# FoX value path: values and transposed probabilities kept in plain fp32, with layout, loads and output matmuls of the prompt attention reworked

A Trainium2 kernel in Tile, reviewed for correctness before it was run.

## The reference

~~~python
import jax, jax.numpy as jnp
from jax import lax
import numpy as np
D_MODEL = 1024
BATCH = 1
SEQ = 1024
DEPTH = 1
DEC_BATCH = 8
DEC_SEQ = 8
PAST_LEN = 2048
PAGE_SIZE = 128
FOX_HEADS = 8
FOX_HEAD_DIM = 64
GLA_HEADS = 4
GLA_KEY_DIM = 64
GLA_VAL_DIM = 128
GLA_GATE_RANK = 16
GLA_GATE_TAU = 16.0
GLA_CHUNK = 64
Q_BLOCK = 128
FFN_DIM = 2752
NORM_EPS = 1e-6
PROJ_SIZES = (
    FOX_HEADS * FOX_HEAD_DIM,
    FOX_HEADS * FOX_HEAD_DIM,
    FOX_HEADS * FOX_HEAD_DIM,
    FOX_HEADS,
    GLA_HEADS * GLA_KEY_DIM,
    GLA_HEADS * GLA_KEY_DIM,
    GLA_HEADS * GLA_VAL_DIM,
    GLA_HEADS * GLA_VAL_DIM,
    GLA_GATE_RANK,
)
PROJ_WIDTH = sum(PROJ_SIZES)
MIX_WIDTH = FOX_HEADS * FOX_HEAD_DIM + GLA_HEADS * GLA_VAL_DIM
kernel_name = 'fox_gla_parallel_heads_macaron_step'
def rmsnorm(x, g):
    x32 = x.astype(jnp.float32)
    y = x32 * lax.rsqrt(jnp.mean(x32 * x32, axis=-1, keepdims=True) + NORM_EPS)
    return (y * g.astype(jnp.float32)).astype(x.dtype)
def swiglu(x, w_gu, w_down):
    gate, up = jnp.split(x @ w_gu, 2, axis=-1)
    return (jax.nn.silu(gate) * up) @ w_down
def macaron_half(x, g_pre, w_gu, w_down, g_post):
    return x + 0.5 * rmsnorm(swiglu(rmsnorm(x, g_pre), w_gu, w_down), g_post)
def project(u, w_in, b_f, w_a2, b_a):
    B, T, _ = u.shape
    z = u @ w_in
    offs = np.cumsum(PROJ_SIZES)[:-1].tolist()
    fq, fk, fv, ff, gq, gk, gv, gg, ga = jnp.split(z, offs, axis=-1)
    fq = fq.reshape(B, T, FOX_HEADS, FOX_HEAD_DIM)
    fk = fk.reshape(B, T, FOX_HEADS, FOX_HEAD_DIM)
    fv = fv.reshape(B, T, FOX_HEADS, FOX_HEAD_DIM)
    logf = jax.nn.log_sigmoid((ff + b_f).astype(jnp.float32))
    gq = gq.astype(jnp.float32).reshape(B, T, GLA_HEADS, GLA_KEY_DIM) * (GLA_KEY_DIM ** -0.5)
    gk = gk.astype(jnp.float32).reshape(B, T, GLA_HEADS, GLA_KEY_DIM)
    gv = gv.astype(jnp.float32).reshape(B, T, GLA_HEADS, GLA_VAL_DIM)
    gg = gg.reshape(B, T, GLA_HEADS, GLA_VAL_DIM)
    log_a = jax.nn.log_sigmoid((ga @ w_a2 + b_a).astype(jnp.float32)) / GLA_GATE_TAU
    log_a = log_a.reshape(B, T, GLA_HEADS, GLA_KEY_DIM)
    return fq, fk, fv, logf, gq, gk, gv, gg, log_a
def merge(fox_o, gla_o, gla_g, g_gla, w_o):
    B, T = fox_o.shape[:2]
    gla_o = rmsnorm(gla_o, g_gla).astype(fox_o.dtype) * jax.nn.silu(gla_g)
    mix = jnp.concatenate([fox_o.reshape(B, T, -1), gla_o.reshape(B, T, -1)], axis=-1)
    return mix @ w_o
def fox_prompt(q, k, v, logf):
    B, T, H, D = q.shape
    c = jnp.swapaxes(jnp.cumsum(logf, axis=1), 1, 2)
    k_pos = jnp.arange(T)
    scale = D ** -0.5
    def block(i):
        start = i * Q_BLOCK
        qb = lax.dynamic_slice_in_dim(q, start, Q_BLOCK, axis=1)
        cb = lax.dynamic_slice_in_dim(c, start, Q_BLOCK, axis=2)
        s = (jnp.einsum('bqhd,bkhd->bhqk', qb, k).astype(jnp.float32) * scale
             + cb[..., :, None] - c[..., None, :])
        mask = (start + jnp.arange(Q_BLOCK))[:, None] >= k_pos[None, :]
        p = jax.nn.softmax(jnp.where(mask, s, -jnp.inf), axis=-1).astype(v.dtype)
        return jnp.einsum('bhqk,bkhd->bqhd', p, v)
    o = lax.map(block, jnp.arange(T // Q_BLOCK))
    return jnp.moveaxis(o, 0, 1).reshape(B, T, H, D)
def fox_sample(q, k, v, logf, pool_k, pool_v, pool_logf, page_table):
    DB, S, H, D = q.shape
    P = page_table.shape[1] * PAGE_SIZE
    pk = pool_k[page_table].reshape(DB, P, H, D)
    pv = pool_v[page_table].reshape(DB, P, H, D)
    plf = pool_logf[page_table].reshape(DB, P, H).astype(jnp.float32)
    rev = lax.cumsum(plf, axis=1, reverse=True)
    after = jnp.concatenate([rev[:, 1:], jnp.zeros_like(rev[:, :1])], axis=1)
    cn = jnp.swapaxes(jnp.cumsum(logf, axis=1), 1, 2)
    scale = D ** -0.5
    s_past = (jnp.einsum('bqhd,bkhd->bhqk', q, pk).astype(jnp.float32) * scale
              + cn[..., :, None] + jnp.swapaxes(after, 1, 2)[:, :, None, :])
    s_new = (jnp.einsum('bqhd,bkhd->bhqk', q, k).astype(jnp.float32) * scale
             + cn[..., :, None] - cn[..., None, :])
    causal = jnp.tril(jnp.ones((S, S), dtype=bool))
    s_new = jnp.where(causal, s_new, -jnp.inf)
    p = jax.nn.softmax(jnp.concatenate([s_past, s_new], axis=-1), axis=-1).astype(v.dtype)
    return (jnp.einsum('bhqk,bkhd->bqhd', p[..., :P], pv)
            + jnp.einsum('bhqk,bkhd->bqhd', p[..., P:], v))
def gla_chunk(q, k, v, log_a, s0):
    L = q.shape[1]
    b = jnp.cumsum(log_a, axis=1)
    o_inter = jnp.einsum('blhk,bhkv->blhv', q * jnp.exp(b), s0)
    causal = jnp.tril(jnp.ones((L, L), dtype=bool))
    diff = b[:, :, None] - b[:, None, :]
    decay = jnp.exp(jnp.where(causal[None, :, :, None, None], diff, -jnp.inf))
    attn = jnp.einsum('bthk,bshk,btshk->bhts', q, k, decay)
    o_intra = jnp.einsum('bhts,bshv->bthv', attn, v)
    b_last = b[:, -1]
    k_dec = k * jnp.exp(b_last[:, None] - b)
    s_new = jnp.exp(b_last)[..., None] * s0 + jnp.einsum('blhk,blhv->bhkv', k_dec, v)
    return o_inter + o_intra, s_new
def gla_prompt(q, k, v, log_a):
    B, T, H, K = q.shape
    nc = T // GLA_CHUNK
    def to_chunks(a):
        return jnp.moveaxis(a.reshape((B, nc, GLA_CHUNK) + a.shape[2:]), 1, 0)
    def step(s, xs):
        o, s_new = gla_chunk(xs[0], xs[1], xs[2], xs[3], s)
        return s_new, o
    s0 = jnp.zeros((B, H, K, GLA_VAL_DIM), jnp.float32)
    s_fin, o = lax.scan(step, s0, (to_chunks(q), to_chunks(k), to_chunks(v), to_chunks(log_a)))
    return jnp.moveaxis(o, 0, 1).reshape(B, T, H, GLA_VAL_DIM), s_fin
def setup_inputs(seed: int = 0) -> dict:
    key = jax.random.key(seed)
    ks = jax.random.split(key, 32)
    n_pages = PAST_LEN // PAGE_SIZE
    used = DEC_BATCH * n_pages
    n_pool = used + max(1, used // 4)
    def w(k, shape, fan_in):
        return jax.random.normal(k, (DEPTH,) + shape, jnp.float32) * (fan_in ** -0.5)
    def gain(k, n):
        return 1.0 + 0.05 * jax.random.normal(k, (DEPTH, n), jnp.float32)
    x_prompt = jax.random.normal(ks[0], (BATCH, SEQ, D_MODEL), jnp.float32)
    x_sample = jax.random.normal(ks[1], (DEC_BATCH, DEC_SEQ, D_MODEL), jnp.float32)
    cache_k = jax.random.normal(ks[2], (DEPTH, n_pool, PAGE_SIZE, FOX_HEADS, FOX_HEAD_DIM), jnp.float32)
    cache_v = jax.random.normal(ks[3], (DEPTH, n_pool, PAGE_SIZE, FOX_HEADS, FOX_HEAD_DIM), jnp.float32)
    logf_logit = float(np.log(PAST_LEN)) + 2.0 + 0.5 * jax.random.normal(
        ks[4], (DEPTH, n_pool, PAGE_SIZE, FOX_HEADS), jnp.float32)
    cache_logf = jax.nn.log_sigmoid(logf_logit)
    state_gla = 0.5 * jax.random.normal(ks[5], (DEPTH, DEC_BATCH, GLA_HEADS, GLA_KEY_DIM, GLA_VAL_DIM), jnp.float32)
    page_table = jax.random.permutation(ks[6], n_pool)[:used].reshape(DEC_BATCH, n_pages).astype(jnp.int32)
    return {
        'x_prompt': x_prompt,
        'x_sample': x_sample,
        'cache_k': cache_k,
        'cache_v': cache_v,
        'cache_logf': cache_logf,
        'state_gla': state_gla,
        'page_table': page_table,
        'ffn1_norm_pre': gain(ks[7], D_MODEL),
        'ffn1_w_gu': w(ks[8], (D_MODEL, 2 * FFN_DIM), D_MODEL),
        'ffn1_w_down': w(ks[9], (FFN_DIM, D_MODEL), FFN_DIM),
        'ffn1_norm_post': gain(ks[10], D_MODEL),
        'mix_norm_pre': gain(ks[11], D_MODEL),
        'w_in': w(ks[12], (D_MODEL, PROJ_WIDTH), D_MODEL),
        'b_forget': jax.random.uniform(ks[13], (DEPTH, FOX_HEADS), jnp.float32, 1.0, 5.0),
        'w_gate_up': w(ks[14], (GLA_GATE_RANK, GLA_HEADS * GLA_KEY_DIM), GLA_GATE_RANK),
        'b_gate': 0.1 * jax.random.normal(ks[15], (DEPTH, GLA_HEADS * GLA_KEY_DIM), jnp.float32),
        'gla_norm': gain(ks[16], GLA_VAL_DIM),
        'w_out': w(ks[17], (MIX_WIDTH, D_MODEL), MIX_WIDTH),
        'mix_norm_post': gain(ks[18], D_MODEL),
        'ffn2_norm_pre': gain(ks[19], D_MODEL),
        'ffn2_w_gu': w(ks[20], (D_MODEL, 2 * FFN_DIM), D_MODEL),
        'ffn2_w_down': w(ks[21], (FFN_DIM, D_MODEL), FFN_DIM),
        'ffn2_norm_post': gain(ks[22], D_MODEL),
    }
def reference(x_prompt, x_sample, cache_k, cache_v, cache_logf, state_gla, page_table,
              ffn1_norm_pre, ffn1_w_gu, ffn1_w_down, ffn1_norm_post,
              mix_norm_pre, w_in, b_forget, w_gate_up, b_gate, gla_norm, w_out, mix_norm_post,
              ffn2_norm_pre, ffn2_w_gu, ffn2_w_down, ffn2_norm_post):
    hp = x_prompt
    hs = x_sample
    kp_l, vp_l, fp_l, sp_l = [], [], [], []
    ks_l, vs_l, fs_l, ss_l = [], [], [], []
    for l in range(DEPTH):
        hp = macaron_half(hp, ffn1_norm_pre[l], ffn1_w_gu[l], ffn1_w_down[l], ffn1_norm_post[l])
        fq, fk, fv, lf, gq, gk, gv, gg, la = project(rmsnorm(hp, mix_norm_pre[l]), w_in[l],
                                                     b_forget[l], w_gate_up[l], b_gate[l])
        fo = fox_prompt(fq, fk, fv, lf)
        go, s_p = gla_prompt(gq, gk, gv, la)
        hp = hp + rmsnorm(merge(fo, go, gg, gla_norm[l], w_out[l]), mix_norm_post[l])
        hp = macaron_half(hp, ffn2_norm_pre[l], ffn2_w_gu[l], ffn2_w_down[l], ffn2_norm_post[l])
        kp_l.append(fk.astype(cache_k.dtype))
        vp_l.append(fv.astype(cache_v.dtype))
        fp_l.append(lf.astype(cache_logf.dtype))
        sp_l.append(s_p.astype(state_gla.dtype))
        hs = macaron_half(hs, ffn1_norm_pre[l], ffn1_w_gu[l], ffn1_w_down[l], ffn1_norm_post[l])
        fq, fk, fv, lf, gq, gk, gv, gg, la = project(rmsnorm(hs, mix_norm_pre[l]), w_in[l],
                                                     b_forget[l], w_gate_up[l], b_gate[l])
        fo = fox_sample(fq, fk, fv, lf, cache_k[l], cache_v[l], cache_logf[l], page_table)
        go, s_s = gla_chunk(gq, gk, gv, la, state_gla[l].astype(jnp.float32))
        hs = hs + rmsnorm(merge(fo, go, gg, gla_norm[l], w_out[l]), mix_norm_post[l])
        hs = macaron_half(hs, ffn2_norm_pre[l], ffn2_w_gu[l], ffn2_w_down[l], ffn2_norm_post[l])
        ks_l.append(fk.astype(cache_k.dtype))
        vs_l.append(fv.astype(cache_v.dtype))
        fs_l.append(lf.astype(cache_logf.dtype))
        ss_l.append(s_s.astype(state_gla.dtype))
    new_k_prompt = jnp.stack(kp_l, 0)
    new_v_prompt = jnp.stack(vp_l, 0)
    new_logf_prompt = jnp.stack(fp_l, 0)
    new_gla_prompt = jnp.stack(sp_l, 0)
    new_k_sample = jnp.stack(ks_l, 0)
    new_v_sample = jnp.stack(vs_l, 0)
    new_logf_sample = jnp.stack(fs_l, 0)
    new_gla_sample = jnp.stack(ss_l, 0)
    return (hp, hs, new_k_prompt, new_v_prompt, new_logf_prompt, new_gla_prompt,
            new_k_sample, new_v_sample, new_logf_sample, new_gla_sample)
_drawn_inputs = setup_inputs
def setup_inputs(seed=0):
    import zlib
    import numpy as np
    out = dict(_drawn_inputs(seed))
    spreads = {}
    factors = {'cache_logf': 8.0, 'ffn2_norm_post': 3.575}
    for name, (base, spread) in spreads.items():
        noise = np.random.default_rng([zlib.crc32(name.encode()), seed]).standard_normal(out[name].shape)
        drawn = base * np.exp(spread * noise) if base else spread * noise
        out[name] = __import__('jax').numpy.asarray(drawn.astype(out[name].dtype))
    for name, factor in factors.items():
        out[name] = (out[name] * factor).astype(out[name].dtype)
    return out
~~~

## The kernel before

This version passed the check below.

Parts that the change does not touch are left out, as marked.

~~~python
from contextlib import ExitStack
import numpy as np
import concourse.bass as bass
import concourse.tile as tile
from concourse import mybir
from concourse.masks import make_identity
F32 = mybir.dt.float32
F32R = mybir.dt.float32r
I32 = mybir.dt.int32
U8 = mybir.dt.uint8
AF = mybir.ActivationFunctionType
ALU = mybir.AluOpType
AX = mybir.AxisListType
PSUM = bass.MemoryType.PSUM
DRAM = bass.MemoryType.DRAM
P = 128
D = 1024
KB = 8
TP = 1024
TS = 64
T = TP + TS
HALF = 512
H1N = T - HALF
CH = [(0, 256), (256, 256), (512, 256), (768, 320)]
NHB = 22
HB_TAIL = 0
GROUPS = [[0, 1], [2, 3, 4, 5], [6, 7, 8, 9], [10, 11, 12, 13], [14, 15, 16, 17], [18, 19], [20, 21]]
EPS = 1e-6
NW = 3
NRAWW = 2
NSUMS = 3
NCW = 320
NMM = 3
STEP = 2.0
DREDUCE = 6.0
DROWS = 2.0
COL = 0.42e-3
# ... lines 38 to 52 left out
class Sums:
# ... lines 54 to 58 left out
    def load(self, s):
        if self.first is self:
# ... lines 61 to 63 left out
            new = lambda tag: self.f.H.tile([P, 2 * h], F32, name=s.uid(tag), tag=tag, bufs=1)
            x, z = new("wx"), self.f.H.tile([P, 2 * h], F32, name=s.uid("wz"), tag="wz", bufs=2)
# ... lines 66 to 77 left out
class Feed:
# ... lines 79 to 83 left out
    def _raw(self):
# ... lines 85 to 89 left out
        t = s.W.tile([P, KB * P], F32, name=s.uid("wr"), tag="wraw", bufs=NRAWW)
# ... lines 91 to 97 left out
    def _split(self):
# ... lines 99 to 105 left out
        if place is None:
            hi = s.W.tile([P, KB * P], F32R, name=s.uid("wh"), tag="whi", bufs=NW)
            lo = s.W.tile([P, KB * P], F32R, name=s.uid("wl"), tag="wlo", bufs=NW)
# ... lines 109 to 133 left out
class Step:
    def __init__(self, ctx, tc, A, O):
        self.ctx, self.tc, self.nc, self.A, self.O = ctx, tc, tc.nc, A, O
        nc = self.nc
        self.const = ctx.enter_context(tc.tile_pool(name="const", bufs=1))
        self.dram = ctx.enter_context(tc.tile_pool(name="dram", bufs=1, space=DRAM))
# ... lines 140 to 147 left out
        self.ident = cp.tile([P, P], F32, name="ident")
        make_identity(nc, self.ident)
        self.ones = cp.tile([P, P], F32, name="ones")
        nc.vector.memset(self.ones, 1.0)
        self.mhalf = cp.tile([P, 4], F32, name="mhalf")
        nc.vector.memset(self.mhalf, -0.5)
        self.gain = cp.tile([P, 6, KB], F32, name="gain")
    def uid(self, s):
        self.n += 1
        return f"{s}_{self.n}"
    def split(self, hi, lo, src):
        self.keep(self.nc.scalar.copy(hi, src))
        self.keep(self.nc.vector.tensor_tensor(out=lo, in0=src, in1=hi.bitcast(F32), op=ALU.subtract))
# ... lines 161 to 198 left out
    def mm(self, n):
        return self.pm.tile([P, 512], F32, name=self.uid("mm"), tag="mm", bufs=self.nmm)[:, :n]
    def bank(self, i, n):
        if i < self.nmm:
            return self.mm(n)
        return self.px.tile([P, 512], F32, name=self.uid("mx"), tag="mx", bufs=1)[:, :n]
# ... lines 205 to 219 left out
    def square(self, yk, k, n, pool, sums):
        nc = self.nc
        if k < 2:
            sums.append(pool.tile([P, self.ncw], F32, name=self.uid("ss"), tag=f"ss{k}", bufs=self.ssb))
        sq = sums[k] if k < 2 else pool.tile([P, self.ncw], F32, name=self.uid("sq"), tag="sq", bufs=2)
# ... lines 225 to 231 left out
    def ptile(self, kind):
        tag, bufs = self.banks[kind]
        return self.ps.tile([P, 512], F32, name=self.uid("n" + kind), tag=tag, bufs=bufs)
# ... lines 235 to 241 left out
    def rms_quick(self, y, n, pool):
# ... lines 243 to 246 left out
        for k in range(KB):
            tag, bufs = [("ss0", self.ssb), ("ss1", self.ssb), ("sq", 2)][k // 3]
            t = pool.tile([P, self.ncw], F32, name=self.uid("sq"), tag=tag, bufs=bufs)[:, :n]
# ... lines 250 to 261 left out
    def rms_col(self, col, m, pool):
        nc = self.nc
        v = pool.tile([P, 4], F32, name=self.uid("nv"), tag="nv", bufs=6)
# ... lines 265 to 271 left out
    def rms_diag(self, vs, pool):
        m = vs.shape[-1]
        dg = pool.tile([P, (self.ncw + P - 1) // P, P], F32, name=self.uid("dg"), tag="dg", bufs=1)
# ... lines 275 to 284 left out
    def norm(self, y, y0, c0, n, pool, post=None, pre=None, v=None, key=None):
# ... lines 286 to 292 left out
        if post:
            gi, res, out = post
            xs = []
            def fetch():
                k = 2 * len(xs)
                if k < KB:
                    xs.append(pool.tile([P, 2, self.ncw], F32, name=self.uid("x"), tag="x", bufs=self.xb))
# ... lines 300 to 341 left out
    def ffn(self, w_gu, w_dn, f):
# ... lines 343 to 345 left out
        def make(g):
            hid.clear()
            for hb in g:
                hid[hb] = [f.H.tile([P, f.n], F32R, name=self.uid(t), tag=t, bufs=4) for t in ("hh", "hl")]
        def gated(t, src, x):
            if f.tanh:
                nc.scalar.activation(out=t, in_=src, func=AF.Tanh, scale=0.5)
# ... lines 353 to 360 left out
        def sg(hb):
            sgs[hb] = f.H.tile([P, f.n], F32, name=self.uid("sg"), tag="sg", bufs=2)
# ... lines 363 to 376 left out
        def tail(w, c0, n):
# ... lines 378 to 381 left out
            def evac():
                x = None
                if f.tanh:
                    x = f.H.tile([P, NCW], F32, name=self.uid("gx"), tag="gx", bufs=1)[64:, :n]
# ... lines 386 to 464 left out
        def seven(z, w, half, b, done):
# ... lines 466 to 469 left out
            ps = self.mm(n) if z.turn or self.nmm > 3 else self.px.tile([P, 512], F32, name=self.uid("mx"), tag="mx", bufs=1)[:, :n]
# ... lines 471 to 483 left out
        def job_seven(g, hb, i, z, w):
# ... lines 485 to 487 left out
            if i == 0:
# ... lines 489 to 491 left out
                z.up = f.H.tile([P, 2 * n], F32, name=self.uid("up"), tag="up", bufs=1)
# ... lines 493 to 510 left out
            elif i == 2:
                def first(ps):
                    add(t[:, a], z.q, ps)
                    if last:
                        silu(a)
                seven(z, w, 0, "b21", first)
                def second(ps):
                    add(up[:, a], z.v, ps)
                    if last:
                        for fn in (mul, high, low):
                            fn(a)
                seven(z, w, 1, "t4", second)
            else:
                def third(ps):
                    add(t[:, b], z.u, ps)
                    if last:
                        for fn in (silu, mul, high, low):
                            fn(b)
# ... lines 529 to 532 left out
        def sevens():
# ... lines 534 to 539 left out
            for nm, out, p, q in (("t1", b11, b12, b11), ("t3", b12, b22, b12), ("t2", b22, b22, b11), ("t4", b21, b21, b22)):
                for h in (slice(0, 2), slice(2, 4)):
                    nc.gpsimd.tensor_tensor(out=out[:, h], in0=p[:, h], in1=q[:, h], op=ALU.subtract)
                    yield 1.0
                    hi, lo = f.operands[nm]
                    self.split(hi[:, h], lo[:, h], out[:, h])
                    yield 1.0
            self.ready.add(("sevens", f.b0))
        def job_down(g, d2, w, chunks, final):
            wt = None
            if HB_TAIL in g:
                wt = f.H.tile([P, 2 * P], F32R, name=self.uid("wt"), tag="wt", bufs=2)
                nc.scalar.copy(wt[:64, :], w[0][:64, :2 * P].bitcast(F32))
                nc.vector.tensor_copy(wt[64:, :], w[1][64:, :2 * P].bitcast(F32))
            for c in chunks:
# ... lines 555 to 571 left out
        for g, chunks, kind in f.plan:
# ... lines 573 to 575 left out
            if kind == "first":
                jobs.append(([gu(0), gu(1), gu(2)], lambda *ws, g=g: job_first(g, ws), 1))
            elif kind == "last":
                up4 = [gu(2 * hb - 1 + i) for hb in g for i in range(2)]
                dn = [[w_dn[d2][:, 2 * P * g[0]:2 * P * (g[-1] + 1)] for d2 in d] for d in ((0, 1), (2, 3))]
# ... lines 581 to 583 left out
            elif kind == "sevens":
                for hb in g:
                    z, first = Part(), None
                    for i in range(4):
                        it = Sums(w_gu[2 * hb - 1], w_gu[2 * hb], f, first)
                        first = first or it
                        jobs.append(([it], lambda w, g=g, hb=hb, i=i, z=z: job_seven(g, hb, i, z, w), 0))
            else:
# ... lines 592 to 594 left out
            fin = kind == "final"
            cs = [c for c in CH if chunks[0][0] <= c[0] < sum(chunks[-1])] if fin and not f.raw else chunks
            ds = []
            if kind == "sevens":
# ... lines 599 to 612 left out
NU = 25
U_FQ, U_FK, U_GATE, U_FV, U_GG, U_GQ, U_GK, U_GV = 0, 4, 8, 9, 13, 17, 19, 21
ORDER0 = [0, 4, 1, 8, 5, 2, 6, 3, 7, 9, 10, 11, 12, 17, 18, 19, 20, 21, 22, 23, 24, 13, 14, 15, 16]
ORDER1 = [8, 0, 4, 1, 5, 2, 6, 3, 7, 17, 18, 19, 20, 9, 10, 11, 12, 21, 22, 23, 24, 13, 14, 15, 16]
NHEAD = 3
NRAW = 8
NAF = 3
AHEAD = 6
LEAD = 6
NB = 8
DGATE = 8.0
DLOGF = 15.0
NPG = 16
class StepA(Step):
    def setup_a(self):
        cp, nc = self.const, self.nc
        dr = self.dram
        self.qs = dr.tile([2, 4, P, T], F32, name="qs")
        self.ks = dr.tile([2, 4, P, T], F32, name="ks")
        self.vs = dr.tile([4, P, 2, KB, P], F32, name="vs")
        self.vss = dr.tile([4, 2, TS, P], F32, name="vss")
        self.augs = dr.tile([8, 2, TP], F32, name="augs")
        self.cns = dr.tile([2, 8, TS], F32, name="cns")
        self.afs = dr.tile([NB, 2, 8, NPG, P], F32, name="afs")
        self.gqs = dr.tile([2, P, T], F32, name="gqs")
        self.gks = dr.tile([2, P, T], F32, name="gks")
        self.gbs = dr.tile([2, P, T], F32, name="gbs")
        self.ggs = dr.tile([4, P, T], F32, name="ggs")
        self.gvs = dr.tile([9, P, 512], F32, name="gvs")
        self.zero = cp.tile([P, 1], F32, name="zero")
        nc.vector.memset(self.zero, 0.0)
        self.gS = cp.tile([P, 2, P], F32, name="gS")
        self.cend = cp.tile([8, 4], F32, name="cend")
    def load_a(self):
        nc, A = self.nc, self.A
        for nm, shape in (("wa2", [P, 256]), ("ba", [P, 2]), ("rst", [P, 256 + TS])):
            t = self.UB.tile(shape, F32, name=nm)
# ... lines 650 to 653 left out
        self.bf = self.UB.tile([40, 1], F32, name="bf")
# ... lines 655 to 658 left out
    def proj_evac(self, u, c0, n, pt):
        nc, O, st = self.nc, self.O, self.st
        npr = min(n, TP - c0)
        cs = slice(c0, c0 + n)
        if U_GG <= u < U_GQ:
            s = st(F32)
            nc.scalar.activation(out=s[:, :n], in_=pt, func=AF.Tanh, scale=0.5)
            nc.vector.scalar_tensor_tensor(out=s[:, :n], in0=s[:, :n], scalar=1.0, in1=pt, op0=ALU.add, op1=ALU.mult)
            nc.sync.dma_start(self.ggs[u - U_GG][:, cs], s[:, :n])
        elif u < U_GATE:
            i = u - U_FQ if u < U_FK else u - U_FK
            dst = self.qs if u < U_FK else self.ks
            hi, lo = st(F32R), st(F32R)
            sc = 0.125 if u < U_FK else 1.0
            nc.scalar.activation(out=hi[:, :n], in_=pt, func=AF.Copy, scale=sc)
# ... lines 674 to 676 left out
            if u >= U_FK:
                s = st(F32)
                nc.scalar.copy(s[:, :n], pt)
                nc.sync.dma_start(O["kT"][i][:, cs], s[:, :n])
        elif u == U_GATE:
            yield from self.gates(c0, n, pt)
        elif U_FV <= u < U_GG or u >= U_GV:
            s = st(F32)
            nc.scalar.copy(s[:, :n], pt)
            yield 3.0
            tp = self.mm(512)
            bl = blocks(c0, n)
            for j, (o, w) in enumerate(bl):
                nc.tensor.transpose(tp[:w, j * P:(j + 1) * P], s[:, o - c0:o - c0 + w], self.ident)
            full = len([1 for o, w in bl if w == P])
            t0 = c0 // P
            src = tp[:TS, full * P:(full + 1) * P] if full < len(bl) else None
            if u >= U_GV:
                i = u - U_GV
                g = st(F32)
                nc.scalar.copy(g[:, :full * P], tp[:, :full * P])
                gr = g[:, :full * P].rearrange("p (t v) -> p t v", v=P)
                nc.sync.dma_start(self.gvs[t0:t0 + full, :, i * P:(i + 1) * P].rearrange("t p v -> p t v"), gr)
                if src is not None:
                    g2 = st(F32)
                    nc.scalar.copy(g2[:TS, :P], src)
                    nc.sync.dma_start(self.gvs[8, :TS, i * P:(i + 1) * P], g2[:TS, :P])
            else:
                i = u - U_FV
                nc.sync.dma_start(O["vT"][i][:, cs], s[:, :n])
                for e in range(2):
                    hl = st(F32R)[:, :full * P].rearrange("p (t s d) -> p t s d", s=2, d=64)
                    self.split(hl[:, :, 0], hl[:, :, 1], tp[:, :full * P].rearrange("p (t e d) -> p t e d", e=2, d=64)[:, :, e])
                    nc.sync.dma_start(self.vs[i, :, e, t0:t0 + full, :], hl.bitcast(F32).rearrange("p t s d -> p t (s d)"))
                if src is not None:
                    h = st(F32R)
                    self.split(h[:TS, :P], h[:TS, P:2 * P], src)
                    nc.sync.dma_start(self.vss[i].rearrange("s t v -> t s v"), h[:TS, :2 * P].bitcast(F32).rearrange("t (s v) -> t s v", s=2))
        else:
            i, dst, sc = (u - U_GQ, self.gqs, 0.125) if u < U_GK else (u - U_GK, self.gks, 1.0)
            s = st(F32)
            nc.scalar.activation(out=s[:, :n], in_=pt, func=AF.Copy, scale=sc)
            nc.sync.dma_start(dst[i][:, cs], s[:, :n])
    def gates(self, c0, n, pt):
        nc, O = self.nc, self.O
        npr = min(n, TP - c0)
        nb = (n + P - 1) // P
        st = lambda: self.st(F32)
        aux = lambda nm: self.ps.tile([P, 512], F32, name=self.uid(nm), tag="aux", bufs=self.naux)
        rs = self.rst[:, 256:]
        gz = st()
        nc.gpsimd.memset(gz[:, :nb * P], 0.0)
        nc.scalar.copy(gz[:40, :n], pt[64:104])
        nc.vector.tensor_tensor(out=gz[:40, :n], in0=gz[:40, :n], in1=pt[:40], op=ALU.add)
        nc.vector.tensor_scalar(gz[32:40, :n], gz[32:40, :n], self.bf[32:40, :], None, op0=ALU.add)
        yield 6.0
        for i in range(2):
# ... lines 734 to 736 left out
            nc.tensor.matmul(z[:, :n], self.wa2[:, i * P:(i + 1) * P], gz[:, :n], start=True, stop=True)
            e, m = st(), st()
            nc.scalar.activation(out=e[:, :n], in_=z[:, :n], func=AF.Abs, bias=self.ba[:, i:i + 1])
            nc.scalar.activation(out=e[:, :n], in_=e[:, :n], func=AF.Exp, scale=-1.0)
# ... lines 741 to 753 left out
        N = 8 * nb
        gs = st()
        x, e, s, s2, p, lf = [gs[:, 32 * i:32 * i + N] for i in range(6)]
        nc.scalar.activation(out=e, in_=ft[:, :N], func=AF.Abs)
# ... lines 758 to 772 left out
        for j, (bo, bw) in enumerate(blocks(0, n)):
            nc.tensor.transpose(lt[:8, j * P:j * P + bw], lf[:bw, 8 * j:8 * j + 8], self.ident[:bw, :bw])
        cs = st()
        c = c0 // 256
        nc.vector.tensor_tensor_scan(out=cs[:8, :npr], data0=self.ones[:8, :1].to_broadcast([8, npr]), data1=lt[:8, :npr],
# ... lines 778 to 780 left out
        if npr < n:
            nc.vector.tensor_tensor_scan(out=cs[:8, npr:n], data0=rs[:8], data1=lt[:8, npr:n], initial=0.0, op0=ALU.mult, op1=ALU.add)
        for s, ah in enumerate((self.st(F32R), self.st(F32R))):
            if s == 0:
                hi = ah
# ... lines 786 to 791 left out
    def past_bias(self, pool, room):
        nc, A = self.nc, self.A
        big = lambda t: t[:, :KB * P].rearrange("p (h t) -> p h t", t=P)
        idx = pool.tile([P, 1], I32, name="idx", bufs=1)
        nc.sync.dma_start(idx, A["pt_col"])
        later = pool.tile([P, P], F32, name="later", bufs=1)
# ... lines 798 to 803 left out
        tot = pool.tile([P, 8], F32, name="tot", bufs=1)
# ... lines 805 to 810 left out
        for h in range(0, 8, 4):
            hi, lo = [self.st(F32R)[:, :4 * P].rearrange("p (h t) -> p h t", t=P) for _ in range(2)]
            self.split(hi, lo, inc[:, h:h + 4])
            for b in range(NB):
                for s, t in ((0, hi), (1, lo)):
                    nc.sync.dma_start(self.afs[b, s, h:h + 4].rearrange("h g t -> g h t"), t[b * NPG:(b + 1) * NPG].bitcast(F32))
    def page(self, g, dst, pool):
        nc = self.nc
        prev = self.page_dmas[-12:][0] if len(self.page_dmas) >= 12 else None
        with ExitStack() as st:
            if prev is not None:
                st.enter_context(self.tc.issue_after(prev.ins))
            rv = nc.sync.value_load(self.pgt[0:1, g:g + 1], min_val=0, max_val=159)
        self.page_dmas.append(nc.sync.dma_start(dst, pool[bass.ds(rv, 1)].rearrange("o p n -> (o p) n")))
    def sample(self, X, ps):
        nc, A = self.nc, self.A
        NK = NPG * P
        cst = lambda nm, shape, dt=F32: X.tile(shape, dt, name=nm, bufs=1)
        tmp = lambda nm, shape, dt: X.tile(shape, dt, name=nm, tag="ob", bufs=2)
        self.mixs = cst("mixs", [P, 4, TS])
        self.pgt = cst("pgt", [1, P], I32)
        nc.sync.dma_start(self.pgt, A["pt_row"])
# ... lines 833 to 837 left out
        q2 = X.tile([P, 2, 4, TS], F32, name="q2", tag="two", bufs=2)
# ... lines 839 to 849 left out
        def fetch(n):
# ... lines 851 to 853 left out
            raws[n] = raw = X.tile([P, 2, 512], F32, name=self.uid("pr"), tag="raw", bufs=NRAW)
# ... lines 855 to 884 left out
        def key_step(n, p, t):
            raw = page_step(n)
            j, hf, s = t // 4, t % 4 // 2, t % 2
            if t == 0:
                S[p] = X.tile([P, NK + TS], F32, name=self.uid("S"), tag="S", bufs=2)
                mx[p] = X.tile([P, 8], F32, name=self.uid("mx"), tag="mx", bufs=2)
            if t % 4 == 0:
                box["sp"] = ps.tile([P, 512], F32, name=self.uid("sp"), tag="S", bufs=2)
# ... lines 893 to 898 left out
        def new_keys(p):
            sp = ps.tile([P, 512], F32, name=self.uid("sp"), tag="S", bufs=2)
            nc.tensor.matmul(sp[:, :TS], sel, cnr, start=True, stop=False)
            for s in range(2):
                for a in range(4):
                    nc.tensor.matmul(sp[32 * a:32 * a + 32, :TS], qz[p % 2][:, a, s, :], kf[:, a, :], start=False, stop=(s == 1))
            total(p, sp, TS, NK, smask[:, p, :], 4)
        def soft(p):
            m, s = mx[p], S[p]
# ... lines 908 to 910 left out
        def turn(p, j):
            if j == 0:
                box["pT"] = X.tile([P, NPG, P], F32, name=self.uid("pT"), tag="pT", bufs=1)
            pT, s = box["pT"], S[p]
            tp = ps.tile([P, 512], F32, name=self.uid("tp"), tag="pt", bufs=1)
            if j < 4:
                for i in range(4):
                    nc.tensor.transpose(tp[:, P * i:P * i + P], s[:, (4 * j + i) * P:(4 * j + i + 1) * P], self.ident)
                nc.scalar.copy(pT[:, 4 * j:4 * j + 4, :].rearrange("p g c -> p (g c)"), tp)
            else:
                nc.tensor.transpose(tp[:TS, :P], s[:, NK:], self.ident)
                nc.vector.tensor_copy(pN[:TS], tp[:TS, :P])
        def value_step(n, p, t):
            raw = page_step(n)
            if t == 0:
                box["po"] = ps.tile([P, 512], F32, name=self.uid("po"), tag="o", bufs=1)
            po, pT = box["po"][:, :2 * P], box["pT"]
            for a in range(4):
                r = slice(32 * a, 32 * a + 32)
                nc.tensor.matmul(po[r], pT[:, t, r], raw[:, :, a * P:(a + 1) * P], start=(t == 0), stop=False)
            if t == NPG - 1:
                for a in range(4):
                    r = slice(32 * a, 32 * a + 32)
                    nc.tensor.matmul(po[r], pN[:, r], vf[:, :, a * P:(a + 1) * P], start=False, stop=True)
                box["ob"] = X.tile([P, 2 * P], F32, name=self.uid("ob"), tag="ob", bufs=2)
                nc.scalar.activation(out=box["ob"], in_=po, func=AF.Copy, scale=mx[p][:, 7:8])
        def out(p):
            ob = box["ob"]
            ot = ps.tile([P, 512], F32, name=self.uid("ot"), tag="pt", bufs=1)
# ... lines 940 to 946 left out
        NP = NB // 2
# ... lines 948 to 960 left out
        for p in range(NP):
# ... lines 962 to 964 left out
            for j in range(5):
                tn = lambda p=p, j=j: turn(p, j)
                piece(*([paged("K", p + 1, ks.pop(0))] if ks and j % 2 == 0 else []), tn)
            for t in range(NPG):
                fs = [paged("V", p, t)]
                if ks:
                    fs.append(paged("K", p + 1, ks.pop(0)))
                    piece(*fs)
                    if not ks:
                        scored(p + 1)
                else:
# ... lines 976 to 978 left out
        for z in afz:
            nc.scalar.copy(z, self.zero[:, :1].to_broadcast([P, 512]))
        for n in range(AHEAD):
            fetch(n)
        queries(0)
        k2 = X.tile([P, 2, 4, TS], F32, name="k2", tag="two", bufs=2)
        for s in range(2):
            nc.sync.dma_start(k2[:, s], self.ks[s, :, :, TP:].rearrange("a p t -> p a t"))
        kf = cst("kf", [P, 4, TS])
        nc.vector.tensor_tensor(out=kf, in0=k2[:, 0], in1=k2[:, 1], op=ALU.add)
        v2 = X.tile([TS, 2, 512], F32, name="v2", tag="v2", bufs=1)
        for s in range(2):
            nc.sync.dma_start(v2[:, s].rearrange("t (a v) -> t a v", v=P), self.vss[:, s].rearrange("a t v -> t a v"))
        vf = cst("vf", [P, 2, 512])
        nc.gpsimd.memset(vf, 0.0)
        for i in range(2):
            nc.vector.tensor_tensor(out=vf[:TS, i], in0=v2[:, 0], in1=v2[:, 1], op=ALU.add)
        pN = cst("pN", [P, P])
        nc.gpsimd.memset(pN, 0.0)
        smask = cst("smask", [P, NB // 2, TS])
        nc.sync.dma_start(smask, A["smask"])
        selr = tmp("selr", [P, P], F32)
        nc.sync.dma_start(selr, A["sel"])
        sel = cst("sel", [P, P], F32R)
        nc.scalar.copy(sel, selr)
        cnr = cst("cnr", [P, TS], F32R)
        nc.scalar.copy(cnr, self.zero[:, :1].to_broadcast([P, TS]))
        for s in range(2):
            nc.sync.dma_start(cnr[16 * s:16 * s + 16].bitcast(F32), self.cns.rearrange("s h t -> (s h) t"))
# ... lines 1008 to 1012 left out
QC = [(0, 256), (256, 256), (512, 256), (768, 256)]
LEV = [64, 32, 16, 8, 4, 2, 1]
RATE0 = 1.1
RATES = 0.6
# ... lines 1017 to 1019 left out
INSERT = 5
XB = 4
GLOAD = 1
GSTEP = 4
GPOOL = 1
GDVE = 4
class StepB(StepA):
    def setup_b(self, B, w):
        nc, A = self.nc, self.A
        cst = lambda nm, shape, dt=F32: B.tile(shape, dt, name=self.uid(nm), tag=nm, bufs=1)
        for nm, shape, dt in (("gnorm", [P, 1], F32), ("bsel", [TS, NB], F32)):
            t = cst(nm, shape, dt)
            nc.sync.dma_start(t, A[nm])
            setattr(self, nm, t)
        nc.vector.tensor_scalar(self.gnorm, self.gnorm, 0.5, None, op0=ALU.mult)
        lm = B.tile([P, 7, P], I32, name=self.uid("lm"), tag="E", bufs=1)
# ... lines 1036 to 1038 left out
        cm = B.tile([P, P], F32, name=self.uid("cm"), tag="kd", bufs=1)
        nc.sync.dma_start(cm, A["cmask"])
        self.cmask = cst("cmaskr", [P, P], F32R)
        nc.scalar.copy(self.cmask, cm)
        self.identr = cst("identr", [P, P], F32R)
        nc.scalar.copy(self.identr, self.ident)
        self.heads = cst("heads", [P, 2])
        nc.gpsimd.memset(self.heads, 0.0)
# ... lines 1047 to 1051 left out
        nc.gpsimd.memset(self.qd, 0.0)
        self.qb = []
        for i in range(2):
            q = cst(f"qb{i}", [P, 256], F32R)
            nc.scalar.copy(q[64:, :], self.zero[64:, :1].to_broadcast([64, 256]))
            nc.scalar.copy(q[64:66, :], self.ones[64:66, :1].to_broadcast([2, 256]))
            self.qb.append(q)
        self.kb = [cst(f"kb{i}", [P, w], F32R) for i in range(2)]
        for k in self.kb:
            nc.gpsimd.tensor_copy(k[64:, :], self.zero[64:, :1].to_broadcast([64, w]))
    def aux(self, nm, *shape):
        return self.ps.tile(list(shape) or [P, 512], F32, name=self.uid(nm), tag="aux", bufs=self.naux)
    def fox_load(self, c, h, B, w):
        nc = self.nc
        q0, nq = QC[c]
        nk = q0 + nq
        r = slice(64 * (h % 2), 64 * (h % 2) + 64)
        ka = B.tile([P, w], F32R, name=self.uid("ka"), tag="ka", bufs=2)
        kb = self.kb[h % 2]
        qa = B.tile([P, 256], F32R, name=self.uid("qa"), tag="qa", bufs=2)
        qb = self.qb[h % 2]
        f = lambda ap: ap.bitcast(F32)
        for s in range(2):
            nc.sync.dma_start(f(qa[64 * s:64 * s + 64, :]), self.qs[0, h // 2][r, q0:q0 + nq])
            nc.sync.dma_start(f(ka[64 * s:64 * s + 64, :nk]), self.ks[s, h // 2][r, :nk])
        nc.sync.dma_start(f(qb[:64, :]), self.qs[1, h // 2][r, q0:q0 + nq])
        nc.sync.dma_start(f(kb[:64, :nk]), self.ks[0, h // 2][r, :nk])
        nc.sync.dma_start(f(kb[64:66, :nk]), self.augs[h, :, :nk])
        v = B.tile([P, w // P, P], F32R, name=self.uid("v"), tag="v", bufs=2)
        nc.sync.dma_start(f(v[:, :nk // P, :]), self.vs[h // 2, :, h % 2, :nk // P, :])
        return ka, kb, qa, qb, v
    def fox_scores(self, c, i, ld, B, w):
        nc = self.nc
        ka, kb, qa, qb, _ = ld
        g = QC[c][0] // P + i
        n = (g + 1) * P
        qs = slice(i * P, i * P + P)
        sp = self.ps.tile([P, w], F32, name=self.uid("s2"), tag="S", bufs=1024 // w)
        p = B.tile([P, w], F32, name=self.uid("p"), tag="p", bufs=self.fp)
        for o in range(0, n, 512):
            m = min(512, n - o)
            end = o + m == n
            nc.tensor.matmul(sp[:, o:o + m], qa[:, qs], ka[:, o:o + m], start=True, stop=False)
            nc.tensor.matmul(sp[:, o:o + m], qb[:, qs], kb[:, o:o + m], start=False, stop=not end)
            if end:
                nc.tensor.matmul(sp[:, g * P:n], self.identr, self.cmask, start=False, stop=True)
        mx = B.tile([P, 4], F32, name=self.uid("fm"), tag="fm", bufs=4)
# ... lines 1099 to 1103 left out
    def fox_turn(self, c, i, k0, p, pT):
        nc = self.nc
        g = QC[c][0] // P + i
        kn = min(4, g + 1 - k0)
        tp = self.ps.tile([P, 512], F32, name=self.uid("tp"), tag="tp", bufs=1)
        for k in range(kn):
            nc.tensor.transpose(tp[:, k * P:(k + 1) * P], p[:, (k0 + k) * P:(k0 + k + 1) * P], self.ident)
        s = slice(i * P, i * P + P)
        self.split(pT[:, 0, k0:k0 + kn, s], pT[:, 1, k0:k0 + kn, s], tp[:, :kn * P].rearrange("p (k t) -> p k t", t=P))
    def fox_out(self, c, h, v, pT, B, put):
        nc = self.nc
        q0 = QC[c][0]
        e = h % 2
        r, x = slice(64 * e, 64 * e + 64), slice(64 - 64 * e, 128 - 64 * e)
        po = self.aux("po")
        last = q0 // P + 1
        for k in range(last + 1):
            s = slice(0, 256) if k < last else slice(P, 256)
            for j in range(2):
                nc.tensor.matmul(po[:, s], v[:, k, :], pT[:, j, k, s], start=(k == 0 and j == 0), stop=(k == last and j == 1))
        t = B.tile([P, 256], F32, name=self.uid("pl"), tag="pl", bufs=1)
        nc.scalar.copy(t[r], po[x, :256])
        nc.vector.tensor_tensor(out=put(r, h // 2, q0), in0=po[r, :256], in1=t[r], op=ALU.add)
    def fox(self, cs, B, put, w, done=None):
        heads = [(c, h) for c in cs for h in range(8)]
        todo = [(k, i) for k in range(len(heads)) for i in range(2)]
        order = list(todo)
        loads, probs, turned = {}, {}, set()
        def issue():
            if not todo:
                return False
            k, i = todo[0]
            j = order.index((k, i))
            if j - self.fp >= 0 and order[j - self.fp] not in turned:
                return False
            del todo[0]
            probs[k, i] = self.fox_scores(*heads[k][:1], i, loads[k], B, w)
            if i == 1 and k + 1 < len(heads):
                loads[k + 1] = self.fox_load(*heads[k + 1], B, w)
            return True
        loads[0] = self.fox_load(*heads[0], B, w)
        yield
        yield
        while issue():
            yield
        for k, (c, h) in enumerate(heads):
            pT = B.tile([P, 2, w // P, 256], F32R, name=self.uid("pT"), tag="pT", bufs=1)
            for i in range(2):
                for k0 in range(0, QC[c][0] // P + i + 1, 4):
                    self.fox_turn(c, i, k0, probs[k, i], pT)
                    yield
                turned.add((k, i))
                while issue():
                    yield
            self.fox_out(c, h, loads[k][4], pT, B, put)
            if done is not None and h % 2:
                done(h // 2, QC[c][0])
            yield
    def gla_prep(self, ti, B):
        nc = self.nc
        smp = ti == 8
        n = TS if smp else P
        t0 = ti * P
        ld = lambda nm, src, a: self._gl(B, nm, src, a, t0, n)
        b, q, k = ld("gb", self.gbs, 2), ld("gq", self.gqs, 2), ld("gk", self.gks, 2)
        v = B.tile([P, 512], F32, name=self.uid("gv"), tag="gv", bufs=2)
        nc.sync.dma_start(v[:n, :], self.gvs[ti, :n, :])
        lev = [4, 2, 1] if smp else LEV
        L = len(lev)
        nbt = NB if smp else 1
        w = n // nbt
        E = B.tile([P, 7, 2, P], F32, name=self.uid("E"), tag="E", bufs=1)
        gt = lambda nm, shape=(P, 2, P), bufs=1: B.tile(list(shape), F32, name=self.uid(nm), tag=nm, bufs=bufs)
# ... lines 1177 to 1209 left out
    def gla_mid(self, ti, B):
        nc = self.nc
        smp = ti == 8
        n = TS if smp else P
        lev = [4, 2, 1] if smp else LEV
        L = len(lev)
        b, q, k, v, E, kd, eb = self.tile_in[ti]
        gt = lambda nm, shape=(P, 2, P), bufs=1: B.tile(list(shape), F32, name=self.uid(nm), tag=nm, bufs=bufs)
        at = gt("at", (P, 4, P))
        at_ = at[:n, :, :n]
        kq = gt("kn", (P, 2, P))
        nc.vector.tensor_tensor(out=kq[:, :, :n], in0=k, in1=q, op=ALU.mult)
        pd = self.aux("pd", P, 8)
# ... lines 1223 to 1226 left out
        for a in range(2):
            nc.tensor.transpose(pk[:n, a, :], kd[:, a, :n], self.ident)
        kn = gt("kn", (P, 2, P))
        nc.scalar.copy(kn[:n], pk[:n])
        yield
        qe = self.qe
# ... lines 1233 to 1238 left out
        for l0 in range(0, L, 2):
# ... lines 1240 to 1248 left out
            yield
        self.tile_in[ti] = (v, at, kn, el)
    def gla_post(self, ti, put, B):
        nc, A = self.nc, self.A
        smp = ti == 8
        n = TS if smp else P
        nbt = NB if smp else 1
        v, at, kn, el = self.tile_in.pop(ti)
        qe = self.qe
        gt = lambda nm, shape=(P, 2, P), bufs=1: B.tile(list(shape), F32, name=self.uid(nm), tag=nm, bufs=bufs)
        po = self.aux("go", P, 4, P)
        inter = ti > 0
        for h in range(4):
            nc.tensor.matmul(po[:, h, :n], v[:n, h * P:(h + 1) * P], at[:n, 2 * (h % 2) + h // 2, :n], start=(h == 0), stop=(h == 3 and not inter))
        for a in range(2 if inter else 0):
            hs = slice(2 * a, 2 * a + 2)
            if smp:
                for i in range(NB):
                    t = slice(8 * i, 8 * i + 8)
                    nc.tensor.matmul(po[:, hs, t], self.S0[i][:, a, :], qe[:, hs, t], start=False, stop=(a == 1 and i == NB - 1))
            else:
                nc.tensor.matmul(po[:, hs, :n], self.gS[:, a, :], qe[:, hs, :n], start=False, stop=(a == 1))
        o = gt("o", (P, 4, P))
        sq = gt("gsq", (P, 4, P))
# ... lines 1273 to 1318 left out
    def _gl(self, B, nm, src, a, t0, n):
        t = B.tile([P, a, P], F32, name=self.uid(nm), tag=nm, bufs=1 if a == 4 else 2)
        self.nc.sync.dma_start(t[:, :, :n], src[:, :, t0:t0 + n].rearrange("a p t -> p a t"))
        return t[:, :, :n]
    def gla(self, order, B, put):
        self.tile_in = {}
        yield from self.gla_prep(order[0], B)
# ... lines 1326 to 1329 left out
    def states(self, B):
        S0t = B.tile([P, KB, 2 * P], F32, name="S0", bufs=1)
# ... lines 1332 to 1364 left out
    def pool(self, name, keep=False, **kw):
        st = self.ctx if keep else ExitStack()
        return st.enter_context(self.tc.tile_pool(name=name, bufs=1, reuse_waits="tile", **kw)), st.close
    def second(self, p4):
# ... lines 1369 to 1384 left out
        def put(r, a, q0):
            if r.start == 0:
                mo[a] = B.tile([P, 256], F32, name=self.uid("mo"), tag="mo", bufs=2)
            return mo[a][r]
        def done(a, q0):
            nc.sync.dma_start(self.mixd[:, a, q0 - HALF:q0 - HALF + 256], mo[a])
        def gput(ti, t):
# ... lines 1392 to 1399 left out
        R, _ = self.pool("R", keep=True, side="right")
        self.ub = [R.tile([P, KB, H1N], F32R, name=f"ub2{i}") for i in range(2)]
        p4.y = R.tile([P, KB, H1N], F32, name="y1")
# ... lines 1403 to 1413 left out
    def whole(self):
        tc, nc, A, O = self.tc, self.nc, self.A, self.O
        self.setup_a()
        self.y0d = self.dram.tile([P, KB, HALF], F32, name="y0d")
        self.h1 = self.dram.tile([P, KB, T], F32, name="h1")
        self.h2 = self.dram.tile([P, KB, T], F32, name="h2")
        self.mixd = self.dram.tile([P, KB, H1N], F32, name="mixd")
# ... lines 1421 to 1423 left out
        UA, _ = self.pool("UA", keep=True)
        self.ua = [UA.tile([P, KB, HALF], F32R, name=f"ua{i}") for i in range(2)]
# ... lines 1426 to 1428 left out
        self.ub = [UB.tile([P, KB, H1N], F32R, name=f"ub{i}") for i in range(2)]
# ... lines 1430 to 1433 left out
        y0 = F.tile([P, KB, HALF], F32, name="y0")
        y1 = F.tile([P, KB, H1N], F32, name="y1")
# ... lines 1436 to 1440 left out
        G = GROUPS
        MID = [(0, 512), (512, 256), (768, 320)]
        def sums(f, room, old, first=lambda: None):
            m, n = KB // 2 * f.n // 2, f.n // 2
            def rooms():
                cut = lambda r, i: [t[:, i * m:i * m + m].rearrange("p (k n) -> p k n", k=KB // 2) for t in r]
                more = [f.H.tile([P, m], F32R, name=f"t4{i}", bufs=1) for i in range(2)] if f.n > HALF else room
# ... lines 1448 to 1489 left out
        def st2(dt):
            self.turn = not self.turn
            t = "hh" if self.turn else "hl"
            return F.tile([P, H1N], dt, name=self.uid("st"), tag=t, bufs=4)
# ... lines 1494 to 1501 left out
        def start3():
# ... lines 1503 to 1513 left out
            Y, _ = self.pool("Y0", keep=True)
            p3.y = Y.tile([P, KB, HALF], F32, name="y0")
            B, p3.close = self.pool("B0")
            p3.B = p3.N = B
            self.st = lambda dt: B.tile([P, 384], dt, name=self.uid("st"), tag="st", bufs=5)
            self.setup_b(B, HALF)
            def put(r, a, q0):
                return p3.y[r, a, q0:q0 + 256]
            def gput(ti, t):
# ... lines 1523 to 1594 left out
def ffn_w(wgu, wd):
    F = wd.shape[0]
# ... lines 1597 to 1606 left out
NU=25
# ... lines 1608 to 1642 left out
OUTS={'yT':((128,8,1088),f),'kT':((4,128,1088),f),'vT':((4,128,1088),f),'logf':((9,128,8),f),'gp':((128,2,128),f),'gs':((8,128,2,128),f)}
# ... lines 1644 to 1664 left out
def kernel(**inputs):
# ... lines 1666 to 1669 left out
    A = {n: nc.dram_tensor("in_" + n, a.shape, mybir.dt.from_np(a.dtype), kind="ExternalInput").ap() for n, a in arrays.items()}
    O = {n: nc.dram_tensor("out_" + n, s, mybir.dt.from_np(np.dtype(d)), kind="ExternalOutput").ap() for n, (s, d) in OUTS.items()}
# ... lines 1672 to 1677 left out
~~~

## The change

The change drops the high/low float32r split of the FoX values and of the transposed probabilities and runs the probability-times-value product as fp32 matmuls. The DRAM scratch for values holds one fp32 copy per head pair, so one load serves an even head and the odd head after it. In the prompt output, even and odd key blocks accumulate in opposite 64-partition halves of one PSUM bank and are added on evacuation; the first query chunk uses one half only. The decode path loads its new values straight into their zero-padded operand.

~~~diff
--- before.py
+++ after.py
@@ -628,10 +628,10 @@
         cp, nc = self.const, self.nc
         dr = self.dram
         self.qs = dr.tile([2, 4, P, T], F32, name="qs")
         self.ks = dr.tile([2, 4, P, T], F32, name="ks")
-        self.vs = dr.tile([4, P, 2, KB, P], F32, name="vs")
-        self.vss = dr.tile([4, 2, TS, P], F32, name="vss")
+        self.vs = dr.tile([4, P, KB, P], F32, name="vs")
+        self.vss = dr.tile([4, TS, P], F32, name="vss")
         self.augs = dr.tile([8, 2, TP], F32, name="augs")
         self.cns = dr.tile([2, 8, TS], F32, name="cns")
         self.afs = dr.tile([NB, 2, 8, NPG, P], F32, name="afs")
         self.gqs = dr.tile([2, P, T], F32, name="gqs")
@@ -703,16 +703,15 @@
                     nc.sync.dma_start(self.gvs[8, :TS, i * P:(i + 1) * P], g2[:TS, :P])
             else:
                 i = u - U_FV
                 nc.sync.dma_start(O["vT"][i][:, cs], s[:, :n])
-                for e in range(2):
-                    hl = st(F32R)[:, :full * P].rearrange("p (t s d) -> p t s d", s=2, d=64)
-                    self.split(hl[:, :, 0], hl[:, :, 1], tp[:, :full * P].rearrange("p (t e d) -> p t e d", e=2, d=64)[:, :, e])
-                    nc.sync.dma_start(self.vs[i, :, e, t0:t0 + full, :], hl.bitcast(F32).rearrange("p t s d -> p t (s d)"))
+                g = st(F32)
+                nc.scalar.copy(g[:, :full * P], tp[:, :full * P])
+                nc.sync.dma_start(self.vs[i, :, t0:t0 + full, :], g[:, :full * P].rearrange("p (t d) -> p t d", d=P))
                 if src is not None:
-                    h = st(F32R)
-                    self.split(h[:TS, :P], h[:TS, P:2 * P], src)
-                    nc.sync.dma_start(self.vss[i].rearrange("s t v -> t s v"), h[:TS, :2 * P].bitcast(F32).rearrange("t (s v) -> t s v", s=2))
+                    g2 = st(F32)
+                    nc.scalar.copy(g2[:TS, :P], src)
+                    nc.sync.dma_start(self.vss[i], g2[:TS, :P])
         else:
             i, dst, sc = (u - U_GQ, self.gqs, 0.125) if u < U_GK else (u - U_GK, self.gks, 1.0)
             s = st(F32)
             nc.scalar.activation(out=s[:, :n], in_=pt, func=AF.Copy, scale=sc)
@@ -985,15 +984,12 @@
         for s in range(2):
             nc.sync.dma_start(k2[:, s], self.ks[s, :, :, TP:].rearrange("a p t -> p a t"))
         kf = cst("kf", [P, 4, TS])
         nc.vector.tensor_tensor(out=kf, in0=k2[:, 0], in1=k2[:, 1], op=ALU.add)
-        v2 = X.tile([TS, 2, 512], F32, name="v2", tag="v2", bufs=1)
-        for s in range(2):
-            nc.sync.dma_start(v2[:, s].rearrange("t (a v) -> t a v", v=P), self.vss[:, s].rearrange("a t v -> t a v"))
         vf = cst("vf", [P, 2, 512])
         nc.gpsimd.memset(vf, 0.0)
         for i in range(2):
-            nc.vector.tensor_tensor(out=vf[:TS, i], in0=v2[:, 0], in1=v2[:, 1], op=ALU.add)
+            nc.sync.dma_start(vf[:TS, i].rearrange("t (a v) -> t a v", v=P), self.vss.rearrange("a t v -> t a v"))
         pN = cst("pN", [P, P])
         nc.gpsimd.memset(pN, 0.0)
         smask = cst("smask", [P, NB // 2, TS])
         nc.sync.dma_start(smask, A["smask"])
@@ -1076,11 +1072,12 @@
             nc.sync.dma_start(f(ka[64 * s:64 * s + 64, :nk]), self.ks[s, h // 2][r, :nk])
         nc.sync.dma_start(f(qb[:64, :]), self.qs[1, h // 2][r, q0:q0 + nq])
         nc.sync.dma_start(f(kb[:64, :nk]), self.ks[0, h // 2][r, :nk])
         nc.sync.dma_start(f(kb[64:66, :nk]), self.augs[h, :, :nk])
-        v = B.tile([P, w // P, P], F32R, name=self.uid("v"), tag="v", bufs=2)
-        nc.sync.dma_start(f(v[:, :nk // P, :]), self.vs[h // 2, :, h % 2, :nk // P, :])
-        return ka, kb, qa, qb, v
+        if h % 2 == 0:
+            self.v = B.tile([P, w // P, P], F32, name=self.uid("v"), tag="v", bufs=2)
+            nc.sync.dma_start(self.v[:, :nk // P, :], self.vs[h // 2, :, :nk // P, :])
+        return ka, kb, qa, qb, self.v
     def fox_scores(self, c, i, ld, B, w):
         nc = self.nc
         ka, kb, qa, qb, _ = ld
         g = QC[c][0] // P + i
@@ -1108,20 +1105,24 @@
         tp = self.ps.tile([P, 512], F32, name=self.uid("tp"), tag="tp", bufs=1)
         for k in range(kn):
             nc.tensor.transpose(tp[:, k * P:(k + 1) * P], p[:, (k0 + k) * P:(k0 + k + 1) * P], self.ident)
         s = slice(i * P, i * P + P)
-        self.split(pT[:, 0, k0:k0 + kn, s], pT[:, 1, k0:k0 + kn, s], tp[:, :kn * P].rearrange("p (k t) -> p k t", t=P))
+        nc.scalar.copy(pT[:, k0:k0 + kn, s], tp[:, :kn * P].rearrange("p (k t) -> p k t", t=P))
     def fox_out(self, c, h, v, pT, B, put):
         nc = self.nc
         q0 = QC[c][0]
         e = h % 2
         r, x = slice(64 * e, 64 * e + 64), slice(64 - 64 * e, 128 - 64 * e)
         po = self.aux("po")
         last = q0 // P + 1
+        one = last == 1
         for k in range(last + 1):
             s = slice(0, 256) if k < last else slice(P, 256)
-            for j in range(2):
-                nc.tensor.matmul(po[:, s], v[:, k, :], pT[:, j, k, s], start=(k == 0 and j == 0), stop=(k == last and j == 1))
+            out = po[r if one or k % 2 == 0 else x, s]
+            nc.tensor.matmul(out, v[:, k, r], pT[:, k, s], start=(k == 0 or (k == 1 and not one)), stop=(k == last or (k == last - 1 and not one)))
+        if one:
+            nc.scalar.copy(put(r, h // 2, q0), po[r, :256])
+            return
         t = B.tile([P, 256], F32, name=self.uid("pl"), tag="pl", bufs=1)
         nc.scalar.copy(t[r], po[x, :256])
         nc.vector.tensor_tensor(out=put(r, h // 2, q0), in0=po[r, :256], in1=t[r], op=ALU.add)
     def fox(self, cs, B, put, w, done=None):
@@ -1146,9 +1147,9 @@
         yield
         while issue():
             yield
         for k, (c, h) in enumerate(heads):
-            pT = B.tile([P, 2, w // P, 256], F32R, name=self.uid("pT"), tag="pT", bufs=1)
+            pT = B.tile([P, w // P, 256], F32, name=self.uid("pT"), tag="pT", bufs=2)
             for i in range(2):
                 for k0 in range(0, QC[c][0] // P + i + 1, 4):
                     self.fox_turn(c, i, k0, probs[k, i], pT)
                     yield
~~~

## The check

The check is the build for the chip, then a run in the instruction-level simulator with its race detector on. The run must end, and the outputs must be finite and agree with the reference within bounds. The ways it can end:

A. it passes
B. a data race: two accesses to the same memory (SBUF, PSUM or DRAM) that nothing orders, a PSUM bank conflict among them
C. a semaphore race: a wait that different increments can meet, or an increment or clear that is not ordered with a wait and can change what the wait sees
D. deadlock or hang: instructions wait on each other for ever, whether the build finds the cycle, the simulator stops, or the run times out
E. NaN or inf turns up in an output or on the way
F. wrong values: finite, but they differ from the reference by more than the check allows
G. a read of memory that was never written or still holds another tile's data, or an access out of bounds
H. the build refuses the kernel: no space, an operand or instruction that the hardware rules do not allow, or a check of the builder such as low-precision accumulation
I. the chip stops the program with an error

## The review, before the run

**PSUM groups in `fox_out` (most intricate).** `last = q0 // P + 1` gives 1, 3, 5, 7 for the four chunks, so `last` is always odd.
- For `last == 3`: k=0 starts `po[r, 0:256]` and k=1 starts `po[x, 0:256]`. k=2 adds to `r` and stops; k=3 adds to `x` on columns 128:256 and stops.
- Larger chunks only add middle blocks. Every column of both halves is written before `po[x, :256]` and `po[r, :256]` are read.
- The second `start` could clear the first group's written-bits. The Trainium skill's "PSUM — Partial Sum Buffer" page limits the clearing to the bank and the quadrants written. `r` and `x` are 0:64 and 64:128, so they share no quadrant. `value_step` already keeps four groups open in one bank on separate 32-partition strips.
- For `one`: k=0 starts 256 columns and k=1 has `start=False` on 128:256 of the same half. The other half is neither written nor read.

**Operand rules.** `v[:, k, r]` is [128, 64] F32 and `pT[:, k, s]` is at most [128, 256] F32, so dtypes match and the output is 64 partitions at 0 or 64. No float32r operand remains here that would need a rounded producer. fp32 matmuls into column strips already exist in `value_step`. The final add has one PSUM input and one SBUF input, both starting at `r`.

**Value layout.** After the transpose, `tp` is token × (block, e, d). `self.vs[i, :, t0:t0 + full, :]` takes [P, full, 128] with channel 64e+d, and the reader slices `r = 64e..64e+63`. `nk // P` equals `last + 1`, so every block used has been loaded. For chunk (768, 320), `full` is 2 and the 64-token tail goes to `vss[i]`, now [TS, P], matching `g2[:TS, :P]`.

**Shared `self.v`.** `heads` lists h = 0..7 for each c, and loads run in that order. Each odd head therefore returns the tile its even partner allocated, and a new chunk begins at h=0 with a fresh load of the larger `nk`. The tuple in `loads[k]` keeps the right handle after `self.v` moves on.

**Slots for `v` (2 bufs).** The load for pair m+1 needs `fox_out` of head 2m−1 to finish. It is issued for head 2m+2. Formerly the load of head k+1 needed head k−1, so the new distance is three heads, not two. No tighter cycle appears.

**`pT`.** It holds half the bytes with two buffers, so the space is equal. `pT[:, last, 0:128]` is never written and never read, because block `last` uses `slice(P, 256)`. The transposed copy has matching [P, kn, 128] shapes.

**Staging tiles.** A V unit takes 2 or 3 `st` tiles where it took 3 or 4. `st2` alternates tags strictly, so a changed parity does not shorten the distance to reuse. Fewer allocations between two of the long-lived `gates` tiles cannot create a new slot cycle.

**Decode operand `vf`.** The gpsimd memset writes all of it, then two DMAs overwrite partitions 0:64. Tile orders this write after write, the DRAM read after the `vss` writes, and the matmuls after both. Source and destination are both [64, 4, 128]. The rows above 64 remain zero. Dropping `v2` only frees space.

**Evacuation.** For `one`, a single `scalar.copy` writes `put(r, ...)` on the same partitions, and `put` is still called once per head. Otherwise the `t[r]` copy and add are unchanged.

**Numerics.** Plain fp32 replaces a high/low pair whose sum reproduced the value. Splitting even and odd blocks only changes the order of the sums.

**Least trusted.** The two interleaved accumulation groups in `fox_out`, and any omitted line that still expects the old `vs`, `vss` or four-dimensional `pT`. All visible users were converted.

Chances: A 0.90, B 0.02, C 0.005, D 0.015, E 0.005, F 0.025, G 0.01, H 0.015, I 0.005.

Forecast: A.

## The result

The version passed the check. It also gave the right result on a Trainium2 chip.

## Which parts matter

Each of these was run through the same check:

- the change without its part at lines 707 to 714 (from `for e in range(2):`) of the kernel before: was refused by the build ("IndexError: too many indices for AP: access pattern is 4-dimensional, but 5 were indexed /   line 218, in gemm: self.tick(len(ops) * n * COL) /   line 173, in tick: self.step_side()")
- the change without its part at lines 1080 to 1082 (from `v = B.tile([P, w // P, P], F32R, name=self.uid("v"), tag="v", bufs=2)`) of the kernel before: was refused by the build ("IndexError: too many indices for AP: access pattern is 4-dimensional, but 5 were indexed /   line 1529, in first: yield from together(self.fox((0, 1), B, put, HALF), linear()) /   line 49, in together: if next(g, live) is live:")
- the change without its part at lines 1120 to 1150 (from `for k in range(last + 1):`) of the kernel before: was refused by the build ("IndexError: slice (Some(0), Some(128), None) for dimension 2 is out of range [0, 4] for [128, 2, 4, 256] /   line 1526, in first: yield from together(self.fox((0, 1), B, put, HALF), linear()) /   line 49, in together: if next(g, live) is live:")

## Why

**Two accumulation groups in one bank (`fox_out`).** This is the place where wrong values could most easily have come in.
- `last = q0 // P + 1` is 1, 3, 5 and 7 for the four chunks of `QC`.
- When `one` is false, k=0 starts `po[r, 0:256]` and k=1 starts `po[x, 0:256]`. Later even and odd blocks add to the half of their parity. Block `last` is odd and covers only columns 128:256.
- `r` and `x` are partitions 0:64 and 64:128 in some order, so they share no 32-partition quadrant. The Trainium skill's page "PSUM — Partial Sum Buffer" says that a starting matmul clears the written bits only over its bank and the quadrants it writes. The start at k=1 therefore leaves the first group's bits alone.
- Both starting matmuls span all 256 columns, so every word read by `nc.scalar.copy(t[r], po[x, :256])` and by the following add belongs to the current group.

A start at k=0 alone would have let the `x` half add to whatever the bank held wherever its bits were still set. Putting both groups in the same half with two starts would have cleared the first sum's bits. Neither slip was run.

**First chunk.** With `last == 1`, `one` sends both blocks to `r`, and the condition `k == 1 and not one` is false, so the second adds to the first there. The early `return` keeps the code from reading `po[x]`, which this tile never writes. Without the return, unwritten or stale PSUM would have been read (not run).

**Evacuation.** The add takes `in1=t[r]`, so it follows the scalar copy. The two engines do not read that bank at the same time.

**Shared value tile.** `heads` lists h from 0 to 7 within each chunk, and `fox_load` is called in that order. As long as one `fox` generator runs at a time, an odd head therefore returns the tile that its even partner loaded with the same `nk`. `loads[k]` holds its own reference, so a later `self.v` does not alter it. The new tile for head k+1 (k odd) needs the slot last read by `fox_out` of head k−2. Before, it needed the slot of head k−1, so the slot demand is weaker than in the version that already passed.

**Layout.** The writer stores token × (64e+d) in `self.vs[i, :, t0:t0 + full, :]`, and the reader takes `v[:, k, r]` with `r` starting at 64e. Using `v[:, k, :]` would have set both heads' 128 columns against a 64-partition output (not run).

**Transposed probabilities.** For i=0, `fox_turn` fills blocks 0 to `last`−1; for i=1 it fills 0 to `last`. The gap at block `last`, columns 0:128, is skipped by `slice(P, 256)`.

**Decode operand.** `nc.gpsimd.memset(vf, 0.0)` precedes the two DMAs into `vf[:TS, i]` in code order, and Tile orders overlapping writes. Rows 64 and up stay zero.

**What the runs settle.** The full version passed and gave the right result on a chip. The three runs with a part left out were all refused by the build with index errors, because old and new shapes met. The third message reports a tensor of shape [128, 2, 4, 256], the old `pT` at a width of 512, indexed as the new three-dimensional one. These runs show that the writer, reader and tile shapes must change together. They do not test the start flags, the early return or the slot count; those rest on reading and on the full pass.

The error margin and any gain in time are not shown.

## On a chip

For this version the question is answered, since it also gave the right result on a Trainium2 chip. In general a simulator pass leaves open whether silicon clears written bits over the same region when two groups share a bank; here the quadrant rule rests on measurements in the Trainium skill's page "PSUM — Partial Sum Buffer". Nothing shown tells how many inputs or repetitions the chip run covered.

## The review in hindsight

The forecast was right. The deciding step was "`r` and `x` are 0:64 and 64:128, so they share no quadrant", together with the count of `last` as 1, 3, 5 and 7, which closed both the two-group case and the one-group case.

The slot argument also holds. The review compared a distance of three heads with the former two, which makes the demand weaker than in a version known to pass, whatever the value of `self.fp`.

One step was thin. The numerics paragraph says the high/low pair's "sum reproduced the value" and moves on without any bound on the error. The passing run closed that point, not the argument.

## What to carry to other kernels

When two accumulation groups share a PSUM bank, list for every block which partitions and columns it writes and whether it starts. Two groups that are open at once and each have a start must not share a 32-partition quadrant, and every word read later must have been written by its own group. When a scratch layout loses a dimension, convert the writer, the loader and the consumer together; the runs with one part left out were all refused by the build on shape alone, so they say nothing about the order of accesses. When a tile comes to be shared by two trips, recount the distance from its last reader to the load that reuses its slot.
